# A change to a kernel

A Trainium2 kernel in Tile. Each change is traced through the code before it is run; then its result is given, and at the end why.

## The inputs

From the reference program:

~~~python
D_MODEL = 2048
BATCH = 1
SEQ = 256
DEPTH = 2
N_MIXERS = 2
BLOCK = 128
NEG_INF = -1e30
RMS_EPS = 1e-6
FOX_HEAD_DIM = 64
FOX_HEADS = D_MODEL // FOX_HEAD_DIM
FOX_WIDTH = FOX_HEADS * FOX_HEAD_DIM
FOX_IN = 4 * FOX_WIDTH + FOX_HEADS
SWA_HEAD_DIM = 64
SWA_Q_HEADS = D_MODEL // SWA_HEAD_DIM
SWA_KV_HEADS = SWA_Q_HEADS // 8
SWA_GROUP = SWA_Q_HEADS // SWA_KV_HEADS
SWA_WINDOW = 128
SWA_WIDTH = SWA_Q_HEADS * SWA_HEAD_DIM
SWA_KV_WIDTH = SWA_KV_HEADS * SWA_HEAD_DIM
SWA_IN = 2 * SWA_WIDTH + 2 * SWA_KV_WIDTH
ROPE_THETA = 500000.0
ROT_DIM = SWA_HEAD_DIM // 4
N_FOX_LAYERS = (DEPTH + 1) // 2
N_SWA_LAYERS = DEPTH // 2
kernel_name = "fox_swa_sink_interleaved_gated_hybrid"
_drawn_inputs = setup_inputs
def setup_inputs(seed: int = 0) -> dict:
    key = jax.random.key(seed)
    ks = jax.random.split(key, 10)
    x = jax.random.normal(ks[0], (BATCH, SEQ, D_MODEL), jnp.float32)
    norm_g = 1.0 + 0.02 * jax.random.normal(ks[1], (DEPTH, D_MODEL), jnp.float32)
    fox_w_in = jax.random.normal(ks[2], (N_FOX_LAYERS, D_MODEL, FOX_IN), jnp.float32) * D_MODEL ** -0.5
    fox_b_f = (jnp.linspace(1.0, 6.0, FOX_HEADS, dtype=jnp.float32)[None, :]
               + 0.1 * jax.random.normal(ks[3], (N_FOX_LAYERS, FOX_HEADS), jnp.float32))
    fox_w_out = jax.random.normal(ks[4], (N_FOX_LAYERS, FOX_WIDTH, D_MODEL), jnp.float32) * FOX_WIDTH ** -0.5
    swa_w_in = jax.random.normal(ks[5], (N_SWA_LAYERS, D_MODEL, SWA_IN), jnp.float32) * D_MODEL ** -0.5
    swa_sinks = 0.5 * jax.random.normal(ks[6], (N_SWA_LAYERS, SWA_Q_HEADS), jnp.float32)
    swa_w_out = jax.random.normal(ks[7], (N_SWA_LAYERS, SWA_WIDTH, D_MODEL), jnp.float32) * SWA_WIDTH ** -0.5
    final_g = 1.0 + 0.02 * jax.random.normal(ks[8], (D_MODEL,), jnp.float32)
    return {"x": x, "norm_g": norm_g, "fox_w_in": fox_w_in, "fox_b_f": fox_b_f,
            "fox_w_out": fox_w_out, "swa_w_in": swa_w_in, "swa_sinks": swa_sinks,
            "swa_w_out": swa_w_out, "final_g": final_g}
def setup_inputs(seed=0):
    import zlib
    import numpy as np
    out = dict(_drawn_inputs(seed))
    spreads = {}
    factors = {'norm_g': 6.62, 'swa_sinks': 60.662, 'final_g': 8.166}
    for name, (base, spread) in spreads.items():
        noise = np.random.default_rng([zlib.crc32(name.encode()), seed]).standard_normal(out[name].shape)
        drawn = base * np.exp(spread * noise) if base else spread * noise
        out[name] = __import__('jax').numpy.asarray(drawn.astype(out[name].dtype))
    for name, factor in factors.items():
        out[name] = (out[name] * factor).astype(out[name].dtype)
    return out
~~~

## The kernel

This version passes the check below. Parts that the changes do not touch are left out, as marked.

~~~python
from contextlib import ExitStack
import numpy as np
import concourse.bass as bass
import concourse.tile as tile
from concourse import mybir
from concourse.masks import make_identity
from concourse._compat import with_exitstack
F32 = mybir.dt.float32
F32R = mybir.dt.float32r
AF = mybir.ActivationFunctionType
ALU = mybir.AluOpType
AX = mybir.AxisListType
P = 128
S = 256
D = 2048
KT = D // P
H = 32
HD = 64
KVH = 4
ROT = 16
EPS = 1e-6
HP = 200
WARM = 7
V_PARTS = (1, (1, 1), 1, 2, 2, 3, 3, 2)
QK_PARTS = (1, (1, 1), 1, 2, 2, 4, 4)
NORM0 = 74
FORGET = 8
FORGOT = 22
SINK = 8
BIAS = 14
SCALE_DUE = 8
FOX_DUE = ((21, 51), (51, 82), 111)
FOX_ODD = ((21, 51), (51, 82), 118)
FOX_FIRST = ((58, 94, 14, 32), (75, 109), 125)
FOX_NEXT = ((26, 54), (56, 86), 116)
SWA_DUE = ((35, 64), (52, 80), 90)
SECOND = 10
HALVES = 2
QBUFS = 1
KBUFS = 1
WBUFS = 5
LOOK = WBUFS - 2
NEG = -1e30
LOWEST = -3.4e38
SCALE = HD ** -0.5
@with_exitstack
def trunk(
    ctx: ExitStack,
    tc: tile.TileContext,
    xt_d: bass.AP,
# ... lines 51 to 62 left out
):
    nc = tc.nc
    def mm(*args, **kw):
        tc.keep_in_program_order(nc.tensor.matmul(*args, **kw))
    def transpose(out, in_, ident):
        tc.keep_in_program_order(nc.tensor.transpose(out, in_, ident))
    cpool = ctx.enter_context(tc.tile_pool(name="const", bufs=1))
    g_sb = cpool.tile([P, 3, KT], F32, name="g_sb")
    nc.scalar.dma_start(out=g_sb, in_=g_d)
    big = ctx.enter_context(tc.tile_pool(name="big", bufs=1))
    wpool = ctx.enter_context(tc.tile_pool(name="weights", bufs=WBUFS))
    work = ctx.enter_context(tc.tile_pool(name="work", bufs=2))
    dram = ctx.enter_context(tc.tile_pool(name="dram", bufs=1, space=bass.MemoryType.DRAM))
    ps_acc = ctx.enter_context(tc.tile_pool(name="ps_acc", bufs=2, space=bass.MemoryType.PSUM))
    ps_s = ctx.enter_context(tc.tile_pool(name="ps_s", bufs=1, space=bass.MemoryType.PSUM))
    ps_t = ctx.enter_context(tc.tile_pool(name="ps_t", bufs=2, space=bass.MemoryType.PSUM))
    xs = big.tile([P, KT, 2, S], F32R, name="xs")
    ys = big.tile([P, KT, 2, S], F32R, name="ys")
    xT = big.tile([P, KT, S], F32, name="xT")
    clock = [0]
    due = {}
    def after(steps, fn):
        due.setdefault(clock[0] + max(steps, 1), []).append(fn)
    def tick():
        clock[0] += 1
        for fn in due.pop(clock[0], ()):
            with tc.high_priority(HP):
                fn()
    ones = cpool.tile([P, P], F32, name="ones")
    nc.vector.memset(ones, 1.0)
    warm = ps_s.tile([P, 2, 512], F32, tag="S", name="warm")[:, 0, :]
    for _ in range(WARM):
        mm(warm[:, 0:P], ones, ones, start=True, stop=True)
    def fill_where_not(ap, pattern, base, mult):
        return nc.gpsimd.affine_select(
            out=ap, in_=ap, compare_op=ALU.is_ge, fill=NEG, base=base,
            pattern=pattern, channel_multiplier=mult,
        )
    def inv_rms(sums, name, ps):
        for i, a in enumerate(sums):
            mm(ps[:, 0:S], ones, a, start=i == 0, stop=i == len(sums) - 1)
        v = cpool.tile([P, S], F32, tag="rms_v", name=f"v_{name}")
        nc.vector.tensor_scalar(v, ps[:, 0:S], 1.0 / D, EPS, op0=ALU.mult, op1=ALU.add)
        both = cpool.tile([P, S + 2], F32, tag="rms_r", name=f"r_{name}", bufs=2)
        r = both[:, 0:S]
        nc.scalar.activation(r, v, AF.Ln)
        nc.scalar.activation(r, r, AF.Exp, scale=-0.5)
        t = cpool.tile([P, S], F32, tag="rms_t", name=f"t_{name}")
        nc.vector.scalar_tensor_tensor(out=t, in0=r, scalar=-0.5, in1=r, op0=ALU.mult, op1=ALU.mult)
        nc.vector.tensor_mul(t, t, v)
        nc.vector.scalar_tensor_tensor(out=r, in0=t, scalar=1.5, in1=r, op0=ALU.add, op1=ALU.mult)
        for th in range(2):
            nc.vector.tensor_tensor_reduce(
                out=t[:, 0:P], in0=r[:, th * P : (th + 1) * P], in1=ident, scale=1.0, scalar=0.0,
                op0=ALU.mult, op1=ALU.add, accum_out=both[:, S + th : S + th + 1],
            )
        return both
    def split_x(kt, layer):
        g = g_sb[:, layer, kt : kt + 1]
        nc.scalar.activation(xs[:, kt, 0, :], xT[:, kt, :], AF.Copy, scale=g)
        nc.vector.scalar_tensor_tensor(
            out=xs[:, kt, 1, :], in0=xT[:, kt, :], scalar=g, in1=xs[:, kt, 0, :].bitcast(F32),
            op0=ALU.mult, op1=ALU.subtract,
        )
    class Unit:
        def __init__(self, pieces, kind, consume, n=256, acts=None, halves=True, stages=(), acc=None, apart=None):
            self.kind, self.consume, self.n, self.halves = kind, consume, n, halves
            self.stages, self.acc = stages, acc or (ps_acc, "acc")
            self.apart = apart
            self.acts = xs if acts is None else acts
            self.parts, kt = [], 0
            for src, sizes in pieces:
                off = 0
                for s in sizes:
                    self.parts.append((src, off, sum(sizes), kt, s))
                    off += s
                    kt += s
            assert kt == KT
            self.ps = [None, None]
    loaded = {}
    state = {}
    asked = set()
    def ask(unit, p, eng):
        src, off, total, _, _ = unit.parts[p]
        n = unit.n
        if off == 0 and (unit, p) not in asked:
            asked.add((unit, p))
            given = unit.stages[p] if p < len(unit.stages) else None
            if given is None:
                raw = wpool.tile([P, 1024], F32, tag="wraw", name="wraw", bufs=4)
            else:
                pool, tag, size, bufs = given
                raw = pool.tile([P, size], F32, tag=tag, name="wraw", bufs=bufs)
# ... lines 156 to 165 left out
    def load(unit, p):
        src, off, _, _, s = unit.parts[p]
# ... lines 168 to 170 left out
        w = wpool.tile([P, 2048], F32R, tag="w", name="w")
# ... lines 172 to 178 left out
    def block(unit, p, c):
        _, _, _, kt0, s = unit.parts[p]
        w, a = loaded[unit, p], unit.acts
        if p == 0 and (c == 0 or unit.apart):
            pool, tag, banks = unit.apart if c == 1 else (*unit.acc, 2)
            ps = pool.tile([P, banks, 512], F32, tag=tag, name="acc")
# ... lines 185 to 189 left out
        both, ps = unit.ps[c], unit.ps[c][:, 0:n]
        cs = slice(c * P, (c + 1) * P)
        def operands(i):
            kt = kt0 + i
            if unit.kind == "tok":
                return a[:, kt, 0, cs], a[:, kt, 1, cs], w[:, i]
            return w[:, i, 0, cs], w[:, i, 1, cs], a[:, kt]
        first, last = kt0 == 0, kt0 + s == KT
        ops = [operands(i) for i in range(s)]
        def done():
            if p < len(unit.parts) - 1:
                return
            if unit.apart:
                unit.consume(c, both)
            elif c == 1 and unit.kind == "tok":
                for i in range(2):
                    unit.consume(i, unit.ps[i])
            elif c == 1:
                unit.consume(unit.both)
        def narrow():
            for i, (_, sl, mv) in enumerate(ops):
                mm(ps, sl, mv[:, 0, :], start=False, stop=last and i == s - 1)
                if i % 2:
                    tick()
            done()
        if unit.halves:
            for i, (sh, _, mv) in enumerate(ops):
                mm(both, sh, mv.rearrange("p h n -> p (h n)"), start=first and i == 0, stop=False)
                if i % 2:
                    tick()
# ... lines 220 to 222 left out
        if n == 512:
            for i, (sh, sl, mv) in enumerate(ops):
                mm(ps, sh, mv[:, 0, :], start=first and i == 0, stop=False)
                mm(ps, sh, mv[:, 1, :], start=False, stop=False)
                tick()
                mm(ps, sl, mv[:, 0, :], start=False, stop=last and i == s - 1)
                tick()
        else:
            for i, (sh, sl, mv) in enumerate(ops):
                mm(ps, sh, mv[:, 0, :], start=first and i == 0, stop=False)
                mm(ps, sl, mv[:, 0, :], start=False, stop=False)
            for i, (sh, _, mv) in enumerate(ops):
                mm(ps, sh, mv[:, 1, :], start=False, stop=last and i == s - 1)
                tick()
        done()
        return lambda: None
    def low_half(ps):
        s = work.tile([P, 2, S], F32, tag="half", name="half", bufs=HALVES)
        nc.scalar.copy(s, ps[:, :, S : 2 * S])
        return s
    def each(row):
        return row.unsqueeze(1).to_broadcast([P, 2, S])
    def quarters(src):
        return [(src[q // 2][:, q % 2 * 4 : q % 2 * 4 + 4, :], [4]) for q in range(4)]
    def whole(src, kind, consume, **kw):
        return Unit(quarters(src), kind, consume, **kw)
    def silu(z):
        e = work.tile([P, 2, S], F32, tag="gate_e", name="gate_e", bufs=1)[:, 0 : z.shape[1], :]
        nc.scalar.activation(e, z, AF.Abs)
        nc.scalar.activation(e, e, AF.Exp, scale=-1.0)
        nc.scalar.activation(e, e, AF.Ln, bias=1.0)
        nc.vector.scalar_tensor_tensor(
            out=e, in0=z, scalar=0.0, in1=e, op0=ALU.min, op1=ALU.subtract
        )
        nc.scalar.activation(e, e, AF.Exp)
        nc.vector.tensor_mul(z, z, e)
    def gate_consumer(get_r, group):
        def consume(ps):
            g = group.gt = work.tile([P, 2, S], F32, tag="gt", name="gt", bufs=3)
            nc.vector.tensor_add(g, ps[:, :, 0:S], low_half(ps))
            nc.vector.tensor_mul(g, g, each(get_r()[:, 0:S]))
            silu(g)
        return consume
    BLK = ((slice(0, P), 0), (slice(P, 3 * P), 1))
    def exps(st, nm):
        l = work.tile([P, 2, 2], F32, tag="l", name="l")
        for hh in range(2):
            for rng, qb in BLK:
                nc.scalar.activation(
                    st[:, hh, rng], st[:, hh, rng], AF.Exp,
                    bias=nm[:, qb, hh : hh + 1], accum_out=l[:, qb, hh : hh + 1],
                )
        return l
    def normalise(st, l):
        rl = work.tile([P, 2, 2], F32, tag="rl", name="rl")
        nc.vector.reciprocal(rl, l)
        for hh in range(2):
            for rng, qb in BLK:
                nc.vector.tensor_scalar_mul(st[:, hh, rng], st[:, hh, rng], rl[:, qb, hh : hh + 1])
    def fold(st, l):
        rl = work.tile([P, 2, 2], F32, tag="rl", name="rl")
        nc.vector.reciprocal(rl, l)
        first, second, third = (st[:, :, i * P : (i + 1) * P] for i in range(3))
        for hh in range(2):
            nc.scalar.mul(first[:, hh], first[:, hh], rl[:, 0, hh : hh + 1])
        nc.vector.tensor_add(second, second, third)
        for hh in range(2):
            nc.scalar.mul(second[:, hh], second[:, hh], rl[:, 1, hh : hh + 1])
    TOP, BOTTOM = slice(0, HD), slice(HD, P)
    def stack_q(t):
        q2 = work.tile([P, 2, 2, S], F32R, tag="q2", name="q2", bufs=QBUFS)
        for hh, (w, other) in enumerate(((TOP, BOTTOM), (BOTTOM, TOP))):
            nc.scalar.copy(q2[w, :, hh, :], t[w])
            nc.vector.tensor_sub(q2[other, :, hh, :], t[w], q2[w, :, hh, :].bitcast(F32))
        return [q2[:, j] for j in range(2)]
    class Pair:
        def __init__(self, j, operands, scale, soft, prepare):
            self.j, self.operands, self.scale, self.soft = j, operands, scale, soft
            self.prepare = prepare
        def early(self):
            self.bias = self.prepare()
        def product(self, out, hh, qb, keys):
            q2, kk = self.operands()
            mm(out, q2[:, hh, qb * P : (qb + 1) * P], kk[hh][:, :, 0:keys], start=True, stop=True)
        def reduce(self, high, hh, rng, qb):
            st = self.st[:, hh, rng]
            nc.vector.tensor_tensor_reduce(
                out=st, in0=high, in1=st, scale=self.scale, scalar=LOWEST,
                op0=ALU.add, op1=ALU.max, accum_out=self.mx[:, qb, hh : hh + 1],
            )
        def s(self):
            self.st = work.tile([P, 2, 3 * P], F32, tag="st", name="st")
            self.mx = work.tile([P, 2, 2], F32, tag="mx", name="mx")
            rng, qb = BLK[1]
            ps = ps_s.tile([P, 2, 512], F32, tag="S", name="ps_s")
            for hh in range(2):
                self.product(ps[:, hh], hh, qb, S)
            nc.vector.tensor_add(self.st[:, :, rng], ps[:, :, S:], self.bias[:, :, rng])
            for hh in range(2):
                self.reduce(ps[:, hh, 0:S], hh, rng, qb)
            after(self.second, self.s_first)
        def s_first(self):
            rng, qb = BLK[0]
            ps = ps_s.tile([P, 2, 512], F32, tag="S", name="ps_s")[:, 0, :]
            ps = ps.rearrange("p (h a k) -> p h a k", h=2, k=P)
            for hh in range(2):
                self.product(ps[:, hh], hh, qb, P)
            nc.vector.tensor_add(self.st[:, :, rng], ps[:, :, 1, :], self.bias[:, :, rng])
            for hh in range(2):
                self.reduce(ps[:, hh, 0, :], hh, rng, qb)
            self.soft(self.st, self.mx)
        def t(self, hh, group):
            pt = ps_t.tile([P, 512], F32, tag="T", name="pt")
            for b in range(3):
                transpose(pt[:, b * P : (b + 1) * P], self.st[:, hh, b * P : (b + 1) * P], ident)
            nc.scalar.copy(group.new_pts(self.j, hh)[:, hh, self.j, :], pt[:, 0 : 3 * P])
        def later(self, group, s, t, second=SECOND, bias=BIAS):
            self.second = second
            after(s - bias, self.early)
            after(s, self.s)
            after(t, lambda: self.t(0, group))
            after(t + 4, lambda: self.t(1, group))
    class JointPair(Pair):
        def s(self):
            self.st = work.tile([P, 2, 3 * P], F32, tag="st", name="st")
            self.mx = work.tile([P, 2, 2], F32, tag="mx", name="mx")
            ps = ps_s.tile([P, 2, 512], F32, tag="S", name="ps_s2")
            first = ps[:, :, S:].rearrange("p h (a k) -> p h a k", k=P)
            q2, kk = self.operands()
            for hh in range(2):
                self.product(first[:, hh], hh, 0, P)
            for hh in range(2):
                for part in range(2):
                    mm(
                        ps[:, hh, 0:S], q2[:, hh, P : 2 * P], kk[hh][:, part, :],
                        start=part == 0, stop=part == 1,
                    )
            (rng0, _), (rng1, _) = BLK
            nc.vector.tensor_add(self.st[:, :, rng0], first[:, :, 1, :], self.bias[:, :, rng0])
            for hh in range(2):
                self.reduce(first[:, hh, 0, :], hh, rng0, 0)
            for hh in range(2):
                nc.vector.tensor_tensor_reduce(
                    out=self.st[:, hh, rng1], in0=ps[:, hh, 0:S], in1=self.bias[:, hh, rng1],
                    scale=self.scale, scalar=LOWEST, op0=ALU.add, op1=ALU.max,
                    accum_out=self.mx[:, 1, hh : hh + 1],
                )
            self.soft(self.st, self.mx)
        def later(self, group, s, t):
            after(s, self.s)
            after(t, lambda: self.both_t(group))
        def both_t(self, group):
            pt = ps_t.tile([P, 512], F32, tag="T", name="pt_w")
            pt = pt.rearrange("p (h b k) -> p h b k", h=2, b=2)
            for hh in range(2):
                for b in range(2):
                    transpose(pt[:, hh, b, :], self.st[:, hh, b * P : (b + 1) * P], ident)
            pts = group.new_pts(self.j, 0)[:, :, self.j, :]
            nc.scalar.copy(pts[:, :, 0:P], pt[:, :, 0, :])
            nc.vector.tensor_mul(
                pts[:, :, P:].rearrange("p h (b k) -> p h b k", b=2),
                pt[:, :, 1, :].unsqueeze(2).to_broadcast([P, 2, 2, P]),
                apart.unsqueeze(1).to_broadcast([P, 2, 2, P]),
            )
    class Group:
        pts_home = work, "pts"
        def new_pts(self, j, hh):
            if j == hh == 0:
                pool, tag = self.pts_home
                self.pts = pool.tile([P, 2, 2, 3 * P], F32, tag=tag, name="pts", bufs=1)
            return self.pts
        def attend(self, kt, due, together, same):
            self.kt = kt
            for j, steps in enumerate(due[0:2]):
                self.pair(j).later(self, *steps)
            if together:
                after(due[2], lambda: self.values(together, same))
        def values(self, together, same):
            psys = []
            for G in together:
                psy = ps_t.tile([P, 512], F32, tag="T", name="psy")
                psys.append(psy)
                for js in [slice(0, 2)] if same else [slice(j, j + 1) for j in range(2)]:
                    for hh in range(2):
                        o = psy[hh * HD : (hh + 1) * HD, :].rearrange("p (j n) -> p j n", j=2)[:, js, :]
                        p = G.pts[:, hh, js, :]
                        v = [G.v_of(js.start, b, hh) for b in range(2)]
                        mm(o, v[0], p[:, :, 0:S], start=True, stop=False)
                        mm(o[:, :, P:S], v[1], p[:, :, S : 3 * P], start=False, stop=True)
            for G, psy in zip(together, psys):
                y = G.gt
                out = ys[:, G.kt : G.kt + 2]
                nc.vector.tensor_mul(y, psy.rearrange("p (j n) -> p j n", j=2), y)
                nc.scalar.copy(out[:, :, 0, :], y)
                nc.vector.tensor_sub(out[:, :, 1, :], y, out[:, :, 0, :].bitcast(F32))
    fox_scope = tc.tile_pool(name="fox", bufs=2)
    fox = fox_scope.__enter__()
    r0 = lambda: state["r0"]
    negc_d = dram.tile([H, 3 * P], F32, name="negc_d")
    cq = fox.tile([P, 2, H], F32, name="cq", bufs=1)
    once = fox.tile([P, 2, 3 * P], F32, tag="bc", name="once").rearrange("p a b -> p (a b)")
    ones_row, z, a = (once[0:H, i * S : (i + 1) * S] for i in range(3))
    nc.gpsimd.memset(ones_row, 1.0)
    def forget(zt):
        pt = ps_t.tile([P, 512], F32, tag="T", name="pt_z")
        for th in range(2):
            transpose(pt[0:H, th * P : (th + 1) * P], zt[:, th, :], ident)
        nc.vector.tensor_scalar_add(z, pt[0:H, 0:S], bf_sb)
        nc.scalar.activation(a, z, AF.Abs)
        nc.scalar.activation(a, a, AF.Exp, scale=-1.0)
        nc.scalar.activation(a, a, AF.Ln, bias=1.0)
        nc.vector.scalar_tensor_tensor(out=z, in0=z, scalar=0.0, in1=a, op0=ALU.min, op1=ALU.subtract)
        c = fox.tile([H, S], F32, name="c", bufs=1)
        nc.vector.tensor_tensor_scan(c, ones_row, z, 0.0, op0=ALU.mult, op1=ALU.add)
        nc.vector.tensor_scalar_mul(a, c, -1.0)
        nc.gpsimd.dma_start(out=negc_d[:, 0:P], in_=a[:, 0:P])
        nc.gpsimd.dma_start(out=negc_d[:, P : 3 * P], in_=a)
        def back():
            pt = ps_t.tile([P, 512], F32, tag="T", name="pt_c")
            for th in range(2):
                transpose(pt[:, th * H : (th + 1) * H], c[:, th * P : (th + 1) * P], ident[0:H, 0:H])
            state["forgot"] = True
            nc.vector.tensor_copy(cq, pt[:, 0 : 2 * H].rearrange("p (t h) -> p t h", t=2))
        after(FORGOT, back)
    def scaled(out, ps, scale):
        nc.scalar.activation(out, ps[:, 0:256], AF.Copy, scale=scale)
        nc.vector.scalar_tensor_tensor(
            out=out, in0=ps[:, 256:512], scalar=scale, in1=out, op0=ALU.mult, op1=ALU.add
        )
    class FoxGroup(Group):
        def __init__(self, g):
            self.g = g
        def q(self, ps):
            t = fox.tile([P, 2, S], F32, tag="q", name="q", bufs=1)
            nc.vector.tensor_add(t, ps[:, :, 0:S], low_half(ps))
            nc.vector.tensor_mul(t, t, each(state["r08"][:, 0:S]))
            self.qT = stack_q(t)
        def k(self, ps):
            t = fox.tile([P, 2, S], F32, tag="k", name="k", bufs=1)
            nc.vector.tensor_add(t, ps[:, :, 0:S], low_half(ps))
            nc.vector.tensor_mul(t, t, each(r0()[:, 0:S]))
            kk = self.kT = fox.tile([P, 2, 2, 2, S], F32R, tag="kk", name="kk", bufs=KBUFS)
            for hh, (w, other) in enumerate(((TOP, BOTTOM), (BOTTOM, TOP))):
                nc.scalar.copy(kk[w, :, hh, 0, :], t[w])
                nc.scalar.copy(kk[other, :, hh, 0, :], t[w])
                high = kk[w, :, hh, 0, :].bitcast(F32)
                nc.vector.tensor_sub(kk[w, :, hh, 1, :], t[w], high)
                nc.vector.tensor_sub(kk[other, :, hh, 1, :], t[w], high)
            due = (FOX_FIRST, FOX_NEXT, FOX_DUE, FOX_ODD)[min(self.g, 2 + self.g % 2)] if self.g < 7 else FOX_DUE
            alone = self.g in (0, 7)
            if self.g % 2 and not alone:
                self.pts_home = fox, "pts_odd"
            mates = (self,) if alone else () if self.g % 2 else (groups[self.g - 1], self)
            self.attend(2 * self.g, due, mates, False)
        def v_pair(self, other):
            def consume(c, ps):
                if c == 0:
                    self.vt = fox.tile([P, 2, 512], F32, tag="vg", name="vg", bufs=1)
                    self.vg, other.vg = [None, None], [None, None]
                nc.scalar.mul(self.vt[:, c, :], ps, r0()[:, S + c : S + c + 1])
                self.vg[c], other.vg[c] = (self.vt[:, c, i * 256 : (i + 1) * 256] for i in range(2))
            return consume
        def v(self, c, ps):
            if c == 0:
                self.vt = fox.tile([P, 2, 512], F32, tag="vg", name="vg", bufs=1)
                self.vg = [None, None]
            vg = self.vg[c] = self.vt[:, c, 0:256]
            if self.g > 0:
                scaled(vg, ps, r0()[:, S + c : S + c + 1])
                return
            r = r0()[:, S + c : S + c + 1]
            nc.scalar.mul(self.vt[:, c, 0 : 256 + H], ps[:, 0 : 256 + H], r)
            if c == 1:
                zt = self.vt[:, :, 256 : 256 + H]
                after(FORGET, lambda: forget(zt))
        def pair(self, j):
            h0 = 4 * self.g + 2 * j
            def bias():
                assert "forgot" in state
                bc = fox.tile([P, 2, 3 * P], F32, tag="bc", name="bc")
                nc.gpsimd.dma_start(out=bc, in_=negc_d[h0 : h0 + 2, :].partition_broadcast(P))
                for hh in range(2):
                    diagonal = bc[:, hh, :].rearrange("p (b k) -> p b k", k=P)[:, 0:3:2, :]
                    filled = fill_where_not(diagonal, [[0, 2], [-1, P]], 0, 1)
                if h0 == SINK:
                    with tc.issue_after(filled.ins):
                        nc.gpsimd.dma_start(out=state["sink"], in_=sink_d.partition_broadcast(P))
                return bc
            def soft(st, mx):
                c2 = cq[:, :, h0 : h0 + 2]
                nc.vector.tensor_add(mx, mx, c2)
                nc.vector.tensor_sub(mx, c2, mx)
                normalise(st, exps(st, mx))
            def operands():
                return self.qT[j], (self.kT[:, j, 0], self.kT[:, j, 1])
            return Pair(j, operands, 1.0, soft, bias)
        def v_of(self, j, b, hh):
            return self.vg[b][:, (2 * j + hh) * HD : (2 * j + hh + 1) * HD]
    def cut(source, sizes):
        sizes = [list(n) if isinstance(n, tuple) else [n] for n in sizes]
        ends = np.cumsum([sum(n) for n in sizes]).tolist()
        return [(source(b - sum(n), b), n) for b, n in zip(ends, sizes)]
    units = []
    groups = [FoxGroup(g) for g in range(8)]
    for g, G in enumerate(groups):
# ... lines 528 to 549 left out
        G.units = [uq, uk, ug]
# ... lines 551 to 561 left out
        def consumer(u):
            def consume(ps):
                x = xT[:, 2 * u : 2 * u + 2, :]
                nc.vector.tensor_add(x, low_half(ps), x)
                nc.vector.tensor_add(x, ps[:, :, 0:S], x)
                for c in range(2):
                    done(2 * u + c)
            return consume
        first = [
            whole(src[u], "wgt", consumer(u), acts=ys, acc=(ps_s, "S") if u == 2 else None)
            for u in range(3)
        ]
        return first + [whole(src[u], "wgt", consumer(u), acts=ys) for u in range(3, 8)]
    def square_into(sums, m):
        s = work.tile([P, 2, S], F32, tag="half", name="sq", bufs=HALVES)[:, 0, :]
        nc.scalar.activation(s, xT[:, m, :], AF.Square)
        if m == 0:
            acc = cpool.tile([P, S], F32, tag="ssq", name="acc", bufs=2)
            sums.append(acc)
            nc.gpsimd.tensor_copy(acc, s)
        else:
            nc.gpsimd.tensor_add(sums[0], sums[0], s)
    sums1, sums2 = [], []
    swa = None
    def to_layer1(m):
        split_x(m, 1)
        square_into(sums1, m)
        if m == KT - 1:
            def norm():
                nonlocal swa
                fox_scope.__exit__(None, None, None)
                swa = ctx.enter_context(tc.tile_pool(name="swa", bufs=2))
                state["r1"] = r = inv_rms(
                    sums1, "n1", ps_s.tile([P, 2, 512], F32, tag="S", name="ps_n1")[:, 0, :]
                )
                rope = swa.tile([P, 2, S], F32, name="rope_c", bufs=1)
                nc.sync.dma_start(out=rope, in_=rope_d)
                nc.vector.tensor_mul(rope, rope, r[:, 0:S].unsqueeze(1).to_broadcast([P, 2, S]))
                state["rr"] = rope
                after(20, tail_residual)
            after(19, norm)
    FM = KT - 2
    tail = {}
    def tail_residual():
        pt = ps_t.tile([P, 512], F32, tag="T", name="pt_r")
        for th in range(2):
            for j in range(2):
                o = (2 * th + j) * P
                transpose(pt[:, o : o + P], xT[:, FM + j, th * P : (th + 1) * P], ident)
        tail["x"] = swa.tile([P, 2, 2 * P], F32, name="tail_x", bufs=1)
        nc.scalar.copy(tail["x"], pt.rearrange("p (t f) -> p t f", t=2))
    def to_end(m):
        square_into(sums2, m)
        nc.scalar.mul(xT[:, m, :], xT[:, m, :], g_sb[:, 2, m : m + 1])
        if m == FM - 1:
            tail["g"] = work.tile([P, 2, S], F32, tag="gate_e", name="tail_g", bufs=1)[:, 0, :]
            nc.sync.dma_start(out=tail["g"], in_=tail_g_d.partition_broadcast(P))
            def columns():
                ps = ps_s.tile([P, 2, 512], F32, tag="S", name="ps_cols")[:, 0, :]
                for th in range(2):
                    mm(
                        ps[:, th : th + 1], sums2[0][:, th * P : (th + 1) * P], ones[:, 0:1],
                        start=True, stop=True,
                    )
                tail["ss"] = work.tile([P, 2], F32, tag="mx", name="tail_ss")
                nc.vector.tensor_scalar(
                    tail["ss"], ps[:, 0:2], 1.0 / D, EPS, op0=ALU.mult, op1=ALU.add
                )
            after(16, columns)
    def finish(th, ps):
        t = slice(th * P, (th + 1) * P)
        x = tail["x"][:, th, :]
        nc.vector.tensor_add(x, ps[:, 0 : 2 * P], x)
        rest = work.tile([P, 2, 3 * P], F32, tag="st", name="rest").rearrange("p a b -> p (a b)")
        xg, sq = rest[:, 0:S], rest[:, S : 2 * S]
        ss, v, r, w = (work.tile([P, 1], F32, tag=f"tail{i}", name=f"tail{i}") for i in range(4))
        nc.vector.tensor_tensor_reduce(
            out=sq, in0=x, in1=x, scale=1.0, scalar=0.0, op0=ALU.mult, op1=ALU.add, accum_out=ss
        )
        nc.vector.tensor_scalar(
            v, ss, 1.0 / D, tail["ss"][:, th : th + 1], op0=ALU.mult, op1=ALU.add
        )
        nc.scalar.activation(r, ss, AF.Ln, scale=1.0 / D, bias=tail["ss"][:, th : th + 1])
        nc.scalar.activation(r, r, AF.Exp, scale=-0.5)
        nc.vector.scalar_tensor_tensor(out=w, in0=r, scalar=-0.5, in1=r, op0=ALU.mult, op1=ALU.mult)
        nc.vector.tensor_scalar(w, w, v, 1.5, op0=ALU.mult, op1=ALU.add)
        nc.vector.tensor_mul(r, r, w)
        nc.vector.tensor_mul(xg, x, tail["g"])
        def scale():
            rows = ps_s.tile([P, 2, 512], F32, tag="S", name="rows")[:, 0, :]
            mm(rows[:, 0:P], r.to_broadcast([P, P]), ident, start=True, stop=True)
            nc.scalar.mul(xg, xg, r)
            nc.scalar.dma_start(out=tail_d[th], in_=xg)
            scaled = wpool.tile([P, 2048], F32, tag="w", name="scaled")
            scaled = scaled[:, 0 : FM * P].rearrange("p (m t) -> p m t", t=P)
            m0 = 0
            for i, n in enumerate((2, 4, 4, 4)):
                m1 = m0 + n
                nc.vector.tensor_mul(
                    scaled[:, m0:m1, :], xT[:, m0:m1, t],
                    rows[:, 0:P].unsqueeze(1).to_broadcast([P, n, P]),
                )
                eng = (nc.sync, nc.scalar)[i % 2]
                eng.dma_start(out=out_d[th, :, m0:m1, :], in_=scaled[:, m0:m1, :])
                m0 = m1
        if th == 0:
            after(SCALE_DUE, scale)
        else:
            scale()
    fox_units = units
    first_out = out_units(fox_out_d, to_layer1)
    r1 = lambda: state["r1"]
    hr = ROT // 2
    PARTNER = [i ^ hr if i < ROT else i for i in range(32)]
    def rotate(ps):
        rr = state["rr"]
        t = swa.tile([P, 2, S], F32, tag="rot_t", name="rot_t", bufs=1)
        nc.vector.tensor_add(t, ps[:, :, 0:S], low_half(ps))
        u = swa.tile([P, 2, S], F32, tag="rot", name="rot", bufs=1)
        nc.vector.stream_shuffle(
            u.rearrange("p c s -> p (c s)"), t.rearrange("p c s -> p (c s)"), PARTNER
        )
        nc.vector.tensor_mul(t, t, each(rr[:, 0, :]))
        nc.vector.tensor_mul(u, u, each(rr[:, 1, :]))
        return t, u
    def swa_k(ps):
        kk = state["kk"] = swa.tile([P, KVH, 2, S], F32R, name="kk", bufs=1)
        t, u = rotate(ps)
        for c in range(2):
            ks = work.tile([P, 2, S], F32, tag="gt", name="ks", bufs=3)
            nc.vector.tensor_add(ks[TOP, 0, :], t[TOP, c], u[TOP, c])
            nc.vector.tensor_add(ks[BOTTOM, 1, :], t[BOTTOM, c], u[BOTTOM, c])
            nc.scalar.copy(ks[BOTTOM, 0, :], ks[TOP, 0, :])
            nc.scalar.copy(ks[TOP, 1, :], ks[BOTTOM, 1, :])
            out = kk[:, 2 * c : 2 * c + 2]
            nc.scalar.copy(out[:, :, 0, :], ks)
            nc.vector.tensor_sub(out[:, :, 1, :], ks, out[:, :, 0, :].bitcast(F32))
    def swa_v(c, ps):
        if c == 0:
            state["vs"] = swa.tile([P, 2, 256], F32, name="vs", bufs=1)
        scaled(state["vs"][:, c, :], ps, r1()[:, S + c : S + c + 1])
    class SwaGroup(Group):
        def __init__(self, u):
            self.u = u
        def q(self, ps):
            if self.u % 2:
                self.pts_home = swa, "pts_odd"
            t, u = rotate(ps)
            nc.vector.tensor_add(t, t, u)
            self.qT = stack_q(t)
            self.attend(2 * self.u, SWA_DUE, (self.other, self) if self.u % 2 else (), True)
        def pair(self, j):
            h0 = 4 * self.u + 2 * j
            kv = self.u // 2
            def soft(st, mx):
                sk = sink[:, h0 : h0 + 2].unsqueeze(1).to_broadcast([P, 2, 2])
                nc.vector.tensor_tensor(out=mx, in0=mx, in1=sk, op=ALU.max)
                nc.vector.tensor_scalar_mul(mx, mx, -1.0)
                es = work.tile([P, 2, 2], F32, tag="es", name="es")
                nc.vector.tensor_add(es, mx, sk)
                nc.scalar.activation(es, es, AF.Exp)
                l = exps(st, mx)
                nc.vector.tensor_add(l, l, es)
                fold(st, l)
            def operands():
                kk = state["kk"][:, kv]
                return self.qT[j], (kk, kk)
            pair = JointPair(j, operands, SCALE, soft, None)
            pair.bias = smask.unsqueeze(1).to_broadcast([P, 2, 3 * P])
            return pair
        def v_of(self, j, b, hh):
            kv = self.u // 2
            return state["vs"][:, b, kv * HD : (kv + 1) * HD]
    swa_units = [whole(swa_in_d[8], "wgt", swa_k), whole(swa_in_d[9], "tok", swa_v)]
    swa_groups = [SwaGroup(u) for u in range(8)]
    for u, G in enumerate(swa_groups):
        G.other = swa_groups[u - u % 2]
        swa_units.append(whole(swa_in_d[u], "wgt", G.q))
        swa_units.append(whole(swa_in_d[10 + u], "wgt", gate_consumer(r1, G)))
    last_out = out_units(swa_out_d, to_end)
    last_out[7] = whole(
        swa_out_d[7], "tok", finish, acts=ys, halves=False, apart=(ps_acc, "acc", 2)
    )
    XP = [(0, 1), (1, 3), (3, 4), (4, 6), (6, 8), (8, 12), (12, 16)]
    PLAN = (
# ... lines 747 to 749 left out
    def load_x(q):
        a, b = XP[q]
        eng = nc.scalar if q == 1 else nc.sync
        eng.dma_start(out=xT[:, a:b, :], in_=xt_d[:, a:b, :])
    ssq0 = work.tile([P, 2, S], F32, tag="gate_e", name="ssq0", bufs=1)
    def square_x(j):
        x2 = xT[:, 2 * j : 2 * j + 2, :]
        if j == 0:
            nc.scalar.activation(ssq0, x2, AF.Square)
            return
        sq = work.tile([P, 2, S], F32, tag="gt", name="sq", bufs=3)
        nc.scalar.activation(sq, x2, AF.Square)
        nc.vector.tensor_add(ssq0, ssq0, sq)
        if j == 7:
            nc.vector.tensor_add(ssq0[:, 0, :], ssq0[:, 0, :], ssq0[:, 1, :])
    def norm0():
        state["r0"] = r = inv_rms(
            [ssq0[:, 0, :]], "n0", ps_t.tile([P, 512], F32, tag="T", name="ps_n0")
        )
        r08 = cpool.tile([P, S], F32, name="r08")
        nc.vector.tensor_scalar_mul(r08, r[:, 0:S], SCALE)
        state["r08"] = r08
    def in_turn(units):
        return [(u, p) for u in units for p in range(len(u.parts))]
    def out_stream(units):
        early = [(u, p) for u in units[0:3] for p in range(3)] + [(u, 3) for u in units[0:3]]
        return early + in_turn(units[3:])
# ... lines 777 to 784 left out
    def fetch(upto):
        while fetched[0] < min(upto, len(stream)):
            load(*stream[fetched[0]])
            fetched[0] += 1
    nc.scalar.preload_act_table_set("natural_log_exp_and_others")
    after(NORM0, norm0)
    for what, n in ((step[0], int(step[1:])) for step in PLAN.split()):
        if what == "x":
# ... lines 793 to 795 left out
        elif what == "l":
            with tc.issue_after(state["split"].ins):
                split_x(n, 0)
        elif what == "q":
            with tc.issue_after(state["split"].ins):
                square_x(n)
        else:
            fetch(n)
    bf_sb = cpool.tile([H, 1], F32, name="bf_sb")
    nc.gpsimd.dma_start(out=bf_sb, in_=bf_d)
    ident = cpool.tile([P, P], F32, name="ident")
    make_identity(nc, ident)
    smask = cpool.tile([P, 3 * P], F32, name="smask")
    nc.gpsimd.memset(smask, 0.0)
    fill_where_not(smask[:, 0:P], [[-1, P]], 0, 1)
    fill_where_not(smask[:, P : 2 * P], [[1, P]], -1, -1)
    fill_where_not(smask[:, 2 * P : 3 * P], [[-1, P]], 0, 1)
    apart = cpool.tile([P, 2, P], F32, name="apart")
    nc.gpsimd.memset(apart, 1.0)
    for b, (base, pattern, mult) in enumerate(((-1, -1, 1), (0, 1, -1))):
        nc.gpsimd.affine_select(
            out=apart[:, b, :], in_=apart[:, b, :], compare_op=ALU.is_ge, fill=0.0, base=base,
            pattern=[[pattern, P]], channel_multiplier=mult,
        )
    sink = cpool.tile([P, H], F32, name="sink")
    state["sink"] = sink
    paired = fox_units[fox_units.index(groups[2].units[0]):] + first_out[3:] + last_out[3:7]
    paired += swa_units
    paired = {u for u in paired if u.halves}
    prev, held = None, []
    for i, (u, p) in enumerate(stream):
        if u in paired:
            if p % 2 == 0:
                if prev is not None:
                    block(*prev, 1)()
                    prev = None
                fetch(i + WBUFS)
            held += [block(u, p, c) for c in range(2)]
            if p % 2:
                for k, narrow in enumerate(held):
                    narrow()
                    if k == 1:
                        fetch(i + WBUFS)
                held = []
            continue
        fetch(i + 1 + LOOK)
        if u is last_out[7]:
            if p == 0 and prev is not None:
                block(*prev, 1)()
            block(u, p, 0)()
            continue
        block(u, p, 0)()
        if prev is not None:
            block(*prev, 1)()
        prev = (u, p)
    for p in range(len(last_out[7].parts)):
        block(last_out[7], p, 1)()
def _units(w, n, per):
    k, cols = w.shape
    w = w.reshape(k // P // per, per, P, cols // n, n)
    return np.ascontiguousarray(w.transpose(3, 0, 2, 1, 4))
def _rope():
    half = ROT // 2
    inv = (np.float32(500000.0) ** (-np.arange(half, dtype=np.float32) / np.float32(half))).astype(np.float32)
    ang = inv[:, None] * np.arange(S, dtype=np.float32)[None, :]
    cos, sin = np.cos(ang), np.sin(ang)
    t = np.zeros((2, 2, HD, S), np.float32)
    t[0] = 1.0
    t[0, :, :half], t[0, :, half:ROT] = cos, cos
    t[1, :, :half], t[1, :, half:ROT] = -sin, sin
    return np.ascontiguousarray(t.reshape(2, P, S).transpose(1, 0, 2))
def _layout(x, norm_g, fox_w_in, fox_b_f, fox_w_out, swa_w_in, swa_sinks, swa_w_out, final_g):
# ... lines 868 to 871 left out
    xt = x[0].T.reshape(KT, P, S).transpose(1, 0, 2)
    g = np.concatenate([norm_g, final_g[None]], 0).reshape(3, KT, P).transpose(2, 0, 1)
    fox = _units(win[:, : 4 * D], 256, 8)
    vf = np.concatenate([win[:, 2 * D : 2 * D + 256], win[:, 4 * D :]], 1).reshape(KT, P, 256 + H)
# ... lines 876 to 888 left out
def kernel(**inputs):
# ... lines 890 to 895 left out
    for name, a in _layout(**inputs).items():
        arrays[f"in_{name}_dram"] = a
        args.append(nc.dram_tensor(f"in_{name}_dram", a.shape, _mybir.dt.from_np(a.dtype), kind="ExternalInput").ap())
    for i, shape in enumerate(((2, P, KT - 2, P), (2, P, 2 * P))):
        args.append(nc.dram_tensor(f"out_{i}_dram", shape, F32, kind="ExternalOutput").ap())
# ... lines 901 to 907 left out
~~~

## The check

Each version is built for the chip and then run in the instruction-level simulator with its race detector on. The run must end, and the outputs must be finite and agree with the reference within bounds. A version can fail by a data race, a semaphore race, a deadlock, NaN or inf, wrong values, a read of memory that it has not written, or a refusal by the build. The simulator fills memory that was never written with NaN and refuses most reads of bytes that still belong to an earlier tile. Tile gives a tile its slot at its first write; tiles of one tag take their slots in the order in which the code first writes them, while other ready work may be reordered; a deadlock over slots is found when the kernel is built. The race detector takes semaphore waits and drains, with what follows from them, as order. Queue order serves between TensorE's matmuls and transposes, except in the row-tile case below; on another engine it does not order a compute instruction's write after an earlier compute instruction's read, whatever the distance. It also counts as data races, when nothing orders them, two engines on one PSUM bank and 32-partition quadrant, reads included; two matmuls from different row tiles of one tiling mode into one bank and quadrant; and two Pool instructions in which different Q7 cores both read or both write the same 16 partitions, the cores being counted from each operand's start partition. A wait on an engine's compute instruction covers its earlier compute instructions. Most reads of SBUF or PSUM bytes last written under another tensor's name are refused, padding included.

## Change 1, to the kernel above

~~~diff
--- before.py
+++ after.py
@@ -35,6 +35,7 @@
 FOX_NEXT = ((26, 54), (56, 86), 116)
 SWA_DUE = ((35, 64), (52, 80), 90)
 SECOND = 10
+LAST_HALF = 4
 HALVES = 2
 QBUFS = 1
 KBUFS = 1
@@ -279,15 +280,12 @@
         for hh in range(2):
             for rng, qb in BLK:
                 nc.vector.tensor_scalar_mul(st[:, hh, rng], st[:, hh, rng], rl[:, qb, hh : hh + 1])
-    def fold(st, l):
+    def normalise_rows(st, l):
         rl = work.tile([P, 2, 2], F32, tag="rl", name="rl")
         nc.vector.reciprocal(rl, l)
-        first, second, third = (st[:, :, i * P : (i + 1) * P] for i in range(3))
         for hh in range(2):
-            nc.scalar.mul(first[:, hh], first[:, hh], rl[:, 0, hh : hh + 1])
-        nc.vector.tensor_add(second, second, third)
-        for hh in range(2):
-            nc.scalar.mul(second[:, hh], second[:, hh], rl[:, 1, hh : hh + 1])
+            for rng, qb in BLK:
+                nc.scalar.mul(st[:, hh, rng], st[:, hh, rng], rl[:, qb, hh : hh + 1])
     TOP, BOTTOM = slice(0, HD), slice(HD, P)
     def stack_q(t):
         q2 = work.tile([P, 2, 2, S], F32R, tag="q2", name="q2", bufs=QBUFS)
@@ -372,17 +370,9 @@
             after(s, self.s)
             after(t, lambda: self.both_t(group))
         def both_t(self, group):
-            pt = ps_t.tile([P, 512], F32, tag="T", name="pt_w")
-            pt = pt.rearrange("p (h b k) -> p h b k", h=2, b=2)
-            for hh in range(2):
-                for b in range(2):
-                    transpose(pt[:, hh, b, :], self.st[:, hh, b * P : (b + 1) * P], ident)
-            pts = group.new_pts(self.j, 0)[:, :, self.j, :]
-            nc.scalar.copy(pts[:, :, 0:P], pt[:, :, 0, :])
-            nc.vector.tensor_mul(
-                pts[:, :, P:].rearrange("p h (b k) -> p h b k", b=2),
-                pt[:, :, 1, :].unsqueeze(2).to_broadcast([P, 2, 2, P]),
-                apart.unsqueeze(1).to_broadcast([P, 2, 2, P]),
+            turned = group.new_pts(self.j, 0)[:, group.u % 2 * 2 + self.j]
+            nc.vector.transpose(
+                turned.rearrange("p h k -> p (h k)"), self.st.rearrange("p h k -> p (h k)")
             )
     class Group:
         pts_home = work, "pts"
@@ -410,11 +400,12 @@
                         mm(o, v[0], p[:, :, 0:S], start=True, stop=False)
                         mm(o[:, :, P:S], v[1], p[:, :, S : 3 * P], start=False, stop=True)
             for G, psy in zip(together, psys):
-                y = G.gt
-                out = ys[:, G.kt : G.kt + 2]
-                nc.vector.tensor_mul(y, psy.rearrange("p (j n) -> p j n", j=2), y)
-                nc.scalar.copy(out[:, :, 0, :], y)
-                nc.vector.tensor_sub(out[:, :, 1, :], y, out[:, :, 0, :].bitcast(F32))
+                nc.vector.tensor_mul(G.gt, psy.rearrange("p (j n) -> p j n", j=2), G.gt)
+                self.spread(G)
+        def spread(self, G):
+            y, out = G.gt, ys[:, G.kt : G.kt + 2]
+            nc.scalar.copy(out[:, :, 0, :], y)
+            nc.vector.tensor_sub(out[:, :, 1, :], y, out[:, :, 0, :].bitcast(F32))
     fox_scope = tc.tile_pool(name="fox", bufs=2)
     fox = fox_scope.__enter__()
     r0 = lambda: state["r0"]
@@ -700,12 +691,22 @@
         if c == 0:
             state["vs"] = swa.tile([P, 2, 256], F32, name="vs", bufs=1)
         scaled(state["vs"][:, c, :], ps, r1()[:, S + c : S + c + 1])
+        if c == 1:
+            nc.gpsimd.dma_start(out=vs_d.rearrange("(c p) n -> p c n", c=2), in_=state["vs"])
+            most = work.tile([P, 6, 256], F32, tag="pts", name="vr", bufs=1)
+            rest = swa.tile([P, 2, 256], F32, name="vr_rest", bufs=1)
+            state["vr"] = [most[:, k] for k in range(6)] + [rest[:, k] for k in range(2)]
+            blocks = vs_d.rearrange("(k i) n -> i k n", i=B)
+            for a in range(NB):
+                rows = slice(a * B, (a + 1) * B)
+                nc.gpsimd.dma_start(out=most[rows], in_=blocks[:, 0:6])
+                nc.gpsimd.dma_start(out=rest[rows], in_=blocks[:, 6:8])
+    B, NB = 32, P // 32
+    vs_d = dram.tile([S, 256], F32, name="vs_d")
     class SwaGroup(Group):
         def __init__(self, u):
             self.u = u
         def q(self, ps):
-            if self.u % 2:
-                self.pts_home = swa, "pts_odd"
             t, u = rotate(ps)
             nc.vector.tensor_add(t, t, u)
             self.qT = stack_q(t)
@@ -722,16 +723,60 @@
                 nc.scalar.activation(es, es, AF.Exp)
                 l = exps(st, mx)
                 nc.vector.tensor_add(l, l, es)
-                fold(st, l)
+                normalise_rows(st, l)
             def operands():
                 kk = state["kk"][:, kv]
                 return self.qT[j], (kk, kk)
             pair = JointPair(j, operands, SCALE, soft, None)
             pair.bias = smask.unsqueeze(1).to_broadcast([P, 2, 3 * P])
             return pair
-        def v_of(self, j, b, hh):
+        def new_pts(self, j, hh):
+            if j == self.u % 2 == 0:
+                self.pts = swa.tile([P, 4, 2, 3 * P], F32, tag="turned", name="turned", bufs=1)
+            return self.other.pts
+        def values(self, together, same):
+            if self.u < 7:
+                self.some(together, range(NB), ps_s.tile([P, 2, 512], F32, tag="S", name="psy_s"))
+                return
+            self.some(together, range(2))
+            after(LAST_HALF, lambda: self.some(together, range(2, NB)))
+        def some(self, together, mine, pair=None):
             kv = self.u // 2
-            return state["vs"][:, b, kv * HD : (kv + 1) * HD]
+            turned, vr = self.other.pts, state["vr"]
+            banks = {} if pair is None else {a: pair[:, a] for a in range(2)}
+            for a in mine:
+                if a not in banks:
+                    banks[a] = ps_t.tile([P, 512], F32, tag="T", name="psy")
+            wanted = {}
+            for a in mine:
+                by_block = [(0, list(range(a + 1))), (1, list(range(a, NB + a + 1)))]
+                wanted[a] = [(qb, k, k == ks[0], k == ks[-1]) for qb, ks in by_block for k in ks]
+            for i in range(max(map(len, wanted.values()))):
+                for a in mine:
+                    if i >= len(wanted[a]):
+                        continue
+                    qb, k, first, last = wanted[a][i]
+                    rows = slice(a * B, (a + 1) * B)
+                    for hh in range(2):
+                        out = banks[a][hh * HD : (hh + 1) * HD, 0 : 8 * B]
+                        out = out.rearrange("p (n b i) -> p n b i", n=4, b=2)[:, :, qb, :]
+                        o = qb * P + k * B
+                        mm(
+                            out, vr[k][rows, kv * HD : (kv + 1) * HD], turned[rows, :, hh, o : o + B],
+                            start=first, stop=last, skip_group_check=True, tile_position=(a * B, hh * HD),
+                        )
+            for g, G in enumerate(together):
+                y = G.gt.rearrange("p j (b a i) -> p a (j b) i", b=2, a=NB)
+                here = slice(g * 4 * B, (g + 1) * 4 * B)
+                if pair is not None:
+                    both = pair[:, :, here].rearrange("p a (m i) -> p a m i", i=B)
+                    nc.vector.tensor_mul(y[:, 0:2], both, y[:, 0:2])
+                for a in mine:
+                    if pair is None or a >= 2:
+                        one = banks[a][:, here].rearrange("p (m i) -> p m i", i=B)
+                        nc.vector.tensor_mul(y[:, a], one, y[:, a])
+                if NB - 1 in mine:
+                    self.spread(G)
     swa_units = [whole(swa_in_d[8], "wgt", swa_k), whole(swa_in_d[9], "tok", swa_v)]
     swa_groups = [SwaGroup(u) for u in range(8)]
     for u, G in enumerate(swa_groups):
@@ -810,13 +855,6 @@
     fill_where_not(smask[:, 0:P], [[-1, P]], 0, 1)
     fill_where_not(smask[:, P : 2 * P], [[1, P]], -1, -1)
     fill_where_not(smask[:, 2 * P : 3 * P], [[-1, P]], 0, 1)
-    apart = cpool.tile([P, 2, P], F32, name="apart")
-    nc.gpsimd.memset(apart, 1.0)
-    for b, (base, pattern, mult) in enumerate(((-1, -1, 1), (0, 1, -1))):
-        nc.gpsimd.affine_select(
-            out=apart[:, b, :], in_=apart[:, b, :], compare_op=ALU.is_ge, fill=0.0, base=base,
-            pattern=[[pattern, P]], channel_multiplier=mult,
-        )
     sink = cpool.tile([P, H], F32, name="sink")
     state["sink"] = sink
     paired = fox_units[fox_units.index(groups[2].units[0]):] + first_out[3:] + last_out[3:7]
~~~

### Trace

1. The diff, hunk by hunk.
- `LAST_HALF = 4` is a tick count.
- `fold` becomes `normalise_rows`: four ScalarE multiplies on `st`, with no folding of thirds.
- `both_t` drops the `T` tile `pt_w`, four PE transposes and the `apart` product. One `nc.vector.transpose` goes from `st` to `turned`.
- `Group.values` is split, with its tail in `spread`.
- `swa_v` stores `vs` to DRAM `vs_d` and reloads it four times into `vr` (work tag `pts`) and `vr_rest` (pool `swa`).
- `SwaGroup` gets `new_pts` (tag `turned`), `values` and `some`, using `S` and `T` banks and row tiles.
- `apart` is removed from the constants.

2. ScalarE scaling. `nc.scalar.mul(st[:, hh, rng], ..., rl[:, qb, hh : hh + 1])` covers 0:128 with qb 0 and 128:384 with qb 1, for both hh. All of `st` was written by `reduce` and `exps`. The sums `l` are per row, so the scaling is right before a transpose.

3. The DVE transpose. Is a 32x32-block transpose enough? The Trainium skill says the Vector transpose turns independent 32x32 blocks, not the full square. So `turned[32a+i, idx, hh, 32m+j] = st[32a+j, hh, 32m+i]`. For qb 0, column block m=k is key block k; for qb 1, m=4+k. The code uses `o = qb * P + k * B`, which agrees. Both operands are SBUF F32, [128, 768], with sides divisible by 32. The row holds key i of block k and the column holds query 32a+j.

4. Index into `turned`. `group.u % 2 * 2 + self.j` gives 0,1 for even u and 2,3 for odd. Allocation occurs at j==0 with u even (t=64), before j=1 (t=80). An odd group returns `self.other.pts`, the even group's tile. All four indices are written before `values`.

5. Reuse of `turned` (one slot). A paired unit with four parts of four gives 2 wide and 2 narrow ticks per block, two blocks per part: 32 ticks. If q of even u ends at T, odd q ends at T+64 and values run at T+154. The next even q ends at T+128 and its first `both_t` is at T+192, after T+154. The code order is therefore free of a circular wait.

6. The value copies. `vs_d` row c*128+p is token c*128+p. `blocks[i, k]` is token 32k+i; each of four 32-partition groups gets blocks 0..5 in `most` and 6..7 in `rest`. All 128 partitions and all 6 and 2 blocks are written under these names before reading. The `pts` slot is 6*256*4 = 6144 B, equal to the old [P,2,2,384]. Its earlier owner is the last Fox group's `pts`; no SwaGroup allocates `pts` any more. The DRAM store and reloads are tile accesses, whose dependency Tile turns into waits.

7. Does each query block get all its keys? First a=0: qb 0 has k=0; qb 1 has k=0..4. Middle a=2: qb 0 has 0..2; qb 1 has 2..6. Last a=3: 0..3 and 3..7. A query 128+32a+j sees keys 32a+j+1 to 128+32a+j, hence blocks a..a+4. Omitted blocks are fully masked by `smask`, and partly masked ones hold exponentials of the fill, which are zero. Sums are complete.

8. Row tiles and banks. `tile_position=(a * B, hh * HD)` matches operand partitions 32a and output partitions 0 or 64. Do two row tiles meet in one bank? For u<7, a=0,1 use the two banks of the `S` tile and a=2,3 use two `T` tiles: four banks, one row tile each. For u=7, a=0,1 take two `T` tiles, later a=2,3 take the same slots after the DVE products that read all 256 used columns. Those reads wait for the earlier matmuls, so slot reuse is not left to queue order. No conflict.

9. Accumulation bits. The Trainium skill states that a first matmul clears bits of the bank over written quadrants, leaving data. For one a and hh, qb 0 finishes before qb 1 begins (`by_block` order), and hh 0 and hh 1 occupy different quadrants. The qb 1 start thus clears no open group's bits. A shorter `wanted` list just skips.

10. Output layout. Columns n*64+b*32+i with n=2g+j. `here` takes 128 columns, m=2j+b. The view of `gt` merges j (step 256) and b (step 128) into four steps of 128, with a step 32. Shapes are [P,2,4,32] for the pair and [P,4,32] for one. Each product has one PSUM input, and GpSimd touches no PSUM.

11. Deadlock on `S` or `T`? In `some`, DVE products need `gt`, made 32 ticks after q, before 90. The next `JointPair.s` for the following q comes at 64+35=99, after 90. For u=7, `S` is avoided because `last_out[2]` accumulates there; its own S tiles (35, 52) end before that unit. The late call is at 94. With the printed `out_stream`, the gate takes 32 ticks and nine early parts 72, less the one lagging c=1 block: part 3 begins at about 100. `spread` at 94 is traced before ys 14,15 are read. The stream assembly is left out, but the step counts agree with 90 before.

12. Space, since growth sits in `swa`. Swa: rope, tail_x, rot_t, rot, vs, vr_rest at 2048 each = 12288, kk 8192, turned 12288: 32768. Constants: 192+512+1024+2112+1024+512+1536+128+32+2048+1024 = 10144. Big: 32768+32768+16384 = 81920. Weights: 40960+16384 = 57344. Work: 4096+2048+6144+4096+6144+6144 plus small tiles 512 = 29184. The sum is 211360 B against about 212992 usable by the Trainium skill, so 1632 B remain. Left-out lines of load and ask could hold more tiles; none is assumed.

13. Removed names. `fold`, the constant `apart` and Swa `v_of` have no remaining printed users; `unit.apart` is an attribute. The removed PE transposes carried waits only for their own `T` tile.

14. Weighing. No fault has been followed to a failure. The riskiest new access is the row-tiled matmul into shared pools; `banks = {} if pair is None else {a: pair[:, a] for a in range(2)}` with one `ps_t` tile per other a closes it. Residual doubt lies in the thin space margin and builder rules for 32x64 tiles. The forecast is that the version passes.

Verdict before the run: it passes the check (chance of passing: 77 in 100).

### Result

The version passed the check. It also gave the right result on a Trainium2 chip.

## Why change 1 passed

A near version deadlocked:

~~~text
DeadlockException: Deadlock detected!
Tile w_7668 (needed by I-7669, InstTensorCopy from kernel.py::176) is waiting for a slot of tag 'w' (without tag= or offset=, a tile's tag is its name) of pool 'weights' (bufs=5); all of that tag's slots are held by w_7486, w_7508, w_7530, w_7551, w_7574.
Tile psy_s_7589 (needed by I-7592, InstMatmult from kernel.py::66) is waiting for a slot of tag 'S' of pool 'ps_s' (bufs=1); all of that tag's slots are held by acc_7554.
[cut]
~~~

From that version to this one (the hunks that bear on the fault; one other is left out):

~~~diff
--- before.py
+++ after.py
@@ -36,4 +36,5 @@
 SWA_DUE = ((35, 64), (52, 80), 90)
 SECOND = 10
+LAST_HALF = 4
 HALVES = 2
 QBUFS = 1
@@ -735,16 +736,22 @@
             return self.other.pts
         def values(self, together, same):
+            if self.u < 7:
+                self.some(together, range(NB), ps_s.tile([P, 2, 512], F32, tag="S", name="psy_s"))
+                return
+            self.some(together, range(2))
+            after(LAST_HALF, lambda: self.some(together, range(2, NB)))
+        def some(self, together, mine, pair=None):
             kv = self.u // 2
             turned, vr = self.other.pts, state["vr"]
-            pair = ps_s.tile([P, 2, 512], F32, tag="S", name="psy_s")
-            banks = [pair[:, 0], pair[:, 1]] + [ps_t.tile([P, 512], F32, tag="T", name="psy") for _ in range(2)]
-            wanted = [
-                [[(0, k) for k in range(a + 1)], [(1, k) for k in range(a, NB + a + 1)]] for a in range(NB)
-            ]
-            wanted = [
-                [(qb, k, k == ks[0][1], k == ks[-1][1]) for ks in two for qb, k in ks] for two in wanted
-            ]
-            for i in range(max(map(len, wanted))):
-                for a in range(NB):
+            banks = {} if pair is None else {a: pair[:, a] for a in range(2)}
+            for a in mine:
+                if a not in banks:
+                    banks[a] = ps_t.tile([P, 512], F32, tag="T", name="psy")
+            wanted = {}
+            for a in mine:
+                by_block = [(0, list(range(a + 1))), (1, list(range(a, NB + a + 1)))]
+                wanted[a] = [(qb, k, k == ks[0], k == ks[-1]) for qb, ks in by_block for k in ks]
+            for i in range(max(map(len, wanted.values()))):
+                for a in mine:
                     if i >= len(wanted[a]):
                         continue
@@ -761,11 +768,14 @@
             for g, G in enumerate(together):
                 y = G.gt.rearrange("p j (b a i) -> p a (j b) i", b=2, a=NB)
-                mine = slice(g * 4 * B, (g + 1) * 4 * B)
-                both = pair[:, :, mine].rearrange("p a (m i) -> p a m i", i=B)
-                nc.vector.tensor_mul(y[:, 0:2], both, y[:, 0:2])
-                for a in range(2, NB):
-                    one = banks[a][:, mine].rearrange("p (m i) -> p m i", i=B)
-                    nc.vector.tensor_mul(y[:, a], one, y[:, a])
-                self.spread(G)
+                here = slice(g * 4 * B, (g + 1) * 4 * B)
+                if pair is not None:
+                    both = pair[:, :, here].rearrange("p a (m i) -> p a m i", i=B)
+                    nc.vector.tensor_mul(y[:, 0:2], both, y[:, 0:2])
+                for a in mine:
+                    if pair is None or a >= 2:
+                        one = banks[a][:, here].rearrange("p (m i) -> p m i", i=B)
+                        nc.vector.tensor_mul(y[:, a], one, y[:, a])
+                if NB - 1 in mine:
+                    self.spread(G)
     swa_units = [whole(swa_in_d[8], "wgt", swa_k), whole(swa_in_d[9], "tok", swa_v)]
     swa_groups = [SwaGroup(u) for u in range(8)]
~~~

The easiest place to break was the PSUM slot for the last pair of SWA groups. `last_out[2]` accumulates in `(ps_s, "S")`, a tag with one slot. By the printed tick counts it takes that slot about 76 ticks after the last q unit: 32 for the gate, 48 for units 0 and 1, less a lagging block of 4. It keeps the slot until its part 3, which reads `ys` rows that group 7's `spread` writes. Group 7's `values` falls at 90, inside that span.

The near version took `pair = ps_s.tile(..., name="psy_s")` there for every pair. Its message shows `psy_s_7589` waiting for `S`, held by `acc_7554`, likely `last_out[2]`'s accumulator. That accumulator cannot finish until `psy_s` has been used. The five held `w` slots are likely the same stall seen from the weight loads.

`if self.u < 7:` closes it. Group 7's `values` skips `S` and runs `self.some(together, range(2))`, then `range(2, NB)` after `LAST_HALF`, each half on two `T` slots. `if NB - 1 in mine:` leaves `spread` to the second half, at 94, before part 3 at about 100. For the earlier pairs the next `S` request comes at 99, after 90. The deciding rule, one owner per slot in the order written, comes from the message and the code.

The trace in hindsight. The forecast was right. Step 11 decided it: it names the accumulator of `last_out[2]` on `S`, and 64+35=99, 32+72-4=100 and 94 all recount. Step 14 ranks the row-tiled matmuls as riskiest, while the near run broke on the `S` slot.

Step 13 is false in "carried waits only for their own `T` tile": the removed transposes also read `self.st` and `ident`. The wait on `self.st` now falls to `nc.vector.transpose`, which reads the same tile.

Step 12's 211360 B and 1632 B recount; the pass settles its space doubt and the builder's acceptance of the 32x64 tiles. Step 11's stream order and step 12's sum rested partly on left-out lines.

To carry over. When a change gives an attention step a new tile on a one-slot PSUM tag, count ticks to see which accumulator owns that slot then, above all for the last group, and whether that accumulator needs the step's own output before it can finish.
